# A change to a kernel

A Trainium2 kernel in Tile. Each change is traced through the code before it is run; then its result is given, and at the end why.

## The inputs

From the reference program:

~~~python
D_MODEL = 1024
BATCH = 1
SEQ = 256
DEPTH = 2
MEM_LEN = 256
POOL_WIDTH = 512
POOL_GROUPS = 4
POOL_WINDOWS = (2, 4, 8, 16)
POOL_GROUP_DIM = POOL_WIDTH // POOL_GROUPS
SGU_WIDTH = 512
SGU_GROUPS = 4
SGU_GROUP_DIM = SGU_WIDTH // SGU_GROUPS
CHUNK = 128
IN_COLS = POOL_WIDTH + 2 * SGU_WIDTH + 2 * D_MODEL
XATTN_HEADS = 4
XATTN_HEAD_DIM = D_MODEL // XATTN_HEADS
D_FF = 2816
N_EXPERTS = 8
TOP_K = 2
D_FF_EXPERT = 3584
N_DENSE = (DEPTH + 1) // 2
N_MOE = DEPTH // 2
EPS = 1e-6
kernel_name = "hybrid_pool_sgu_xattn_moe_trunk"
_drawn_inputs = setup_inputs
def setup_inputs(seed: int = 0) -> dict:
    key = jax.random.key(seed)
    ks = jax.random.split(key, 32)
    f32 = jnp.float32
    def nrm(k, shape, scale):
        return jax.random.normal(k, shape, f32) * scale
    def gain(k, shape):
        return 1.0 + 0.02 * jax.random.normal(k, shape, f32)
    return {
        "x": nrm(ks[0], (BATCH, SEQ, D_MODEL), 1.0),
        "mem": nrm(ks[1], (BATCH, MEM_LEN, D_MODEL), 1.0),
        "norm_mem": gain(ks[2], (D_MODEL,)),
        "norm_mix": gain(ks[3], (DEPTH, D_MODEL)),
        "w_in": nrm(ks[4], (DEPTH, D_MODEL, IN_COLS), D_MODEL ** -0.5),
        "pool_mix": nrm(ks[5], (DEPTH, POOL_GROUPS, POOL_GROUP_DIM, POOL_GROUP_DIM), POOL_GROUP_DIM ** -0.5),
        "pool_scale": 1.0 + 0.1 * jax.random.normal(ks[6], (DEPTH, POOL_WIDTH), f32),
        "sgu_ln_g": gain(ks[7], (DEPTH, SGU_WIDTH)),
        "sgu_ln_b": nrm(ks[8], (DEPTH, SGU_WIDTH), 0.02),
        "w_spatial": nrm(ks[9], (DEPTH, SGU_GROUPS, CHUNK, CHUNK), CHUNK ** -0.5),
        "b_spatial": 1.0 + 0.1 * jax.random.normal(ks[10], (DEPTH, SGU_GROUPS, CHUNK), f32),
        "w_branch_a": nrm(ks[11], (DEPTH, POOL_WIDTH, D_MODEL), POOL_WIDTH ** -0.5),
        "w_branch_b": nrm(ks[12], (DEPTH, SGU_WIDTH, D_MODEL), SGU_WIDTH ** -0.5),
        "w_out": nrm(ks[13], (DEPTH, D_MODEL, D_MODEL), D_MODEL ** -0.5),
        "norm_xattn": gain(ks[14], (DEPTH, D_MODEL)),
        "w_xq": nrm(ks[15], (DEPTH, D_MODEL, D_MODEL), D_MODEL ** -0.5),
        "w_xkv": nrm(ks[16], (DEPTH, D_MODEL, 2 * D_MODEL), D_MODEL ** -0.5),
        "w_xo": nrm(ks[17], (DEPTH, D_MODEL, D_MODEL), D_MODEL ** -0.5),
        "norm_ffn": gain(ks[18], (DEPTH, D_MODEL)),
        "w_ff_gu": nrm(ks[19], (N_DENSE, D_MODEL, 2 * D_FF), D_MODEL ** -0.5),
        "w_ff_down": nrm(ks[20], (N_DENSE, D_FF, D_MODEL), D_FF ** -0.5),
        "w_router": nrm(ks[21], (N_MOE, D_MODEL, N_EXPERTS), D_MODEL ** -0.5),
        "w_moe_gu": nrm(ks[22], (N_MOE, N_EXPERTS, D_MODEL, 2 * D_FF_EXPERT), D_MODEL ** -0.5),
        "w_moe_down": nrm(ks[23], (N_MOE, N_EXPERTS, D_FF_EXPERT, D_MODEL), D_FF_EXPERT ** -0.5),
        "norm_final": gain(ks[24], (D_MODEL,)),
    }
def setup_inputs(seed=0):
    import zlib
    import numpy as np
    out = dict(_drawn_inputs(seed))
    spreads = {}
    factors = {'norm_mem': 4.905,
     'sgu_ln_g': 4.553,
     'sgu_ln_b': 4.648,
     'norm_xattn': 8.0,
     'norm_final': 8.166,
     'norm_ffn': 2.996}
    for name, (base, spread) in spreads.items():
        noise = np.random.default_rng([zlib.crc32(name.encode()), seed]).standard_normal(out[name].shape)
        drawn = base * np.exp(spread * noise) if base else spread * noise
        out[name] = __import__('jax').numpy.asarray(drawn.astype(out[name].dtype))
    for name, factor in factors.items():
        out[name] = (out[name] * factor).astype(out[name].dtype)
    return out
~~~

## The kernel

This version passes the check below. Parts that the changes do not touch are left out, as marked.

~~~python
from contextlib import ExitStack
import numpy as np
import concourse.bass as bass
import concourse.tile as tile
from concourse import mybir
from concourse.bass import ds
from concourse._compat import with_exitstack
F32 = mybir.dt.float32
F32R = mybir.dt.float32r
I32 = mybir.dt.int32
U32 = mybir.dt.uint32
AF = mybir.ActivationFunctionType
ALU = mybir.AluOpType
AX = mybir.AxisListType
PSUM = bass.MemoryType.PSUM
D = 1024
T = 256
NT = 2
KB = 8
DEPTH = 2
HEADS = 4
D_FF = 2816
NE = 8
D_FE = 3584
EPS = 1e-6
WINDOWS = (2, 4, 8, 16)
BIG = 4096.0
NJ = D_FF // 256
EJ = D_FE // 512
EC = 6 * EJ
C_BAND = 0
C_FIRST = C_BAND + 512
C_OFF = C_FIRST + 512
C_END = C_OFF + 64
K_PART = 128
K_RANK = 129
K_LESS = 137
K_END = 145
S_WSP = 0
S_MIX = 512
S_END = 1024
S_LN = S_END
V_SCALE = 0
V_BSP = 4
V_END = 8
BACC = {"dynamic_dma_scratch_size": 1024}
LOOK_FIRST = 3
LOOK = 2
LOOK_PHASE = 2
SPARE = {15: "r8", 17: "w4"}
WEIGHT_BUFS = {"raw": 15, "whi": 4, "wlo": 4}
ACT_BUFS = {"w4": 2, "w2": 9, "r8": 4, "sel": 2}
SPLIT = ((0, 0), (0, 1), (1, 0))
RANK = (-1, 4, 0, 1, 5, 2, 6, 3)
NARROW = (1, 4, 6)
FEW = 4
LAST = ((0, 0, (0, 1)), (0, 1, (0, 1)), (1, 0, (0, 1)), (1, 1, (0,)), (1, 1, (1,)))
def nothing():
    pass
class Trunk:
    def __init__(self, ctx, tc, a, out):
        self.tc, self.nc, self.a, self.out = tc, tc.nc, a, out
        ep = ctx.enter_context
        self.cp = ep(tc.tile_pool(name="const", bufs=1))
        self.wp = Slots(ep(tc.tile_pool(name="weights", bufs=1)), WEIGHT_BUFS)
        self.ap = Slots(ep(tc.tile_pool(name="act", bufs=1)), ACT_BUFS)
        self.sp = ep(tc.tile_pool(name="small", bufs=4))
        self.pp = ep(tc.tile_pool(name="psum", bufs=8, space=PSUM))
        self.cst = self.cp.tile([128, K_END], F32, name="cst")
        self.x = [self.cp.tile([128, D], F32, name=f"x{t}") for t in range(NT)]
        self.pending = []
        self.fetched = None
        self.nhalf = self.cp.tile([128, NT], F32, name="nhalf")
        head = self.cp.tile([128, 128 + KB], F32, name="head")
        self.head, self.ident, self.mem_g = head, head[:, :128], head[:, 128:]
        self.scl = self.cp.tile([128, DEPTH * V_END], F32, name="scl")
        mem_r = self.cp.tile([128, NT], F32, name="mem_r")
        self.mem_r = [mem_r[:, t:t + 1] for t in range(NT)]
    def bank(self):
        return self.pp.tile([128, 512], F32, name="bank", tag="bank")
    def small(self, n, dt=F32):
        return self.sp.tile([128, n], dt, name=f"small{n}", tag=f"small{n}{dt}")
    def fetch(self, src, tag="raw"):
        if tag == "w4":
            raw = [self.ap.tile([128, 1024], F32, name="raw", tag=tag) for _ in range(2)]
            for h in range(2):
                self.fetched = self.nc.sync.dma_start(raw[h], src[:, h * 1024:(h + 1) * 1024])
            return raw
        raw = (self.wp if tag == "raw" else self.ap).tile([128, 2048], F32, name="raw", tag=tag)
        self.fetched = self.nc.sync.dma_start(raw, src)
        return [raw[:, :1024], raw[:, 1024:]]
    def half(self, r, pool=False):
        hi = self.wp.tile([128, 2, 512], F32R, name="whi")
        lo = self.wp.tile([128, 2, 512], F32R, name="wlo")
        h2 = hi.rearrange("p a b -> p (a b)")
        i = self.nc.scalar.activation(h2, r, AF.Copy)
        engine = self.nc.gpsimd if pool else self.nc.vector
        j = engine.tensor_tensor(lo.rearrange("p a b -> p (a b)"), r, h2.bitcast(F32), op=ALU.subtract)
        self.halved = i, j
        return hi, lo
    def weights(self, src):
        raw = self.fetch(src)
        return [self.half(raw[0]), self.half(raw[1])]
    def products(self, terms, first, last, late=None):
        mm = self.nc.tensor.matmul
        seen = set()
        for ps, a, w in terms:
            for v in a:
                mm(ps, v, w[0], start=first and id(ps) not in seen, stop=False)
                seen.add(id(ps))
        def low():
            left = [id(ps) for ps, _, _ in terms]
            for ps, a, w in terms:
                left.remove(id(ps))
                mm(ps, a[0], w[1], start=False, stop=last and id(ps) not in left)
        if late is None:
            low()
# ... lines 118 to 121 left out
    def split(self, hi, lo, src, engine=None):
        self.nc.scalar.activation(hi, src, AF.Copy)
        (engine or self.nc.vector).tensor_tensor(lo, src, hi.bitcast(F32), op=ALU.subtract)
    def accumulate(self, ps, lhs, halves, k0=0, first=True, last=True):
        for j, (hi, lo) in enumerate(halves):
            self.products([(ps, lhs(k0 + 2 * j + i), (hi[:, i], lo[:, i])) for i in range(2)],
                          first and j == 0, last and j == len(halves) - 1)
            if j == min(1, len(halves) - 1):
                self.flush()
        return ps
    def block(self, lhs, w, i, nchunk, ahead=None):
        stream = ahead or Stream(self, [w[c] for c in range(i * nchunk, (i + 1) * nchunk)])
        def one(t):
            return self.accumulate(self.bank(), lhs[t], stream.take(2 * nchunk))
        return [lambda: one(0), lambda: one(1)]
    def rstd(self, ms, r=None, n=1):
        v = self.small(n)
        self.nc.gpsimd.tensor_scalar_add(v, ms, EPS)
        r = self.small(n) if r is None else r
        self.nc.gpsimd.tensor_tensor(r, v, self.nhalf[:, :n], op=ALU.pow)
        return r
    def gain(self, row, g=None):
        g = self.wp.tile([128, 2048], F32, name="gain", tag="raw")[:, :D] if g is None else g
        with self.tc.issue_after(self.fetched.ins) if self.fetched else ExitStack():
            self.nc.sync.dma_start(g, bass.AP(tensor=row.tensor, offset=row.offset, ap=[[0, 128], [1, D]]))
        return g
    def rms(self, pool, x, g):
        nc = self.nc
        hn = pool.tile([128, D], F32, name="hn", tag="w4")
        ms = self.small(1)
        nc.scalar.activation(hn, x, AF.Square, scale=1.0 / 32.0, accum_out=ms)
        r = self.rstd(ms)
        nc.vector.scalar_tensor_tensor(hn, x, r, g, op0=ALU.mult, op1=ALU.mult)
        return hn
    def new_t(self, pool, tag="r8"):
        v = pool.tile([128, 2, KB, 128], F32R, name="tsplit", tag=tag)
        return v[:, 0], v[:, 1]
    def transpose_half(self, src, q, dst, scale=None):
        ps = self.bank()
        for i in range(4):
            k = 4 * q + i
            self.nc.tensor.transpose(ps[:, i * 128:(i + 1) * 128], src[:, k * 128:(k + 1) * 128], self.ident)
        h = dst[0][:, 4 * q:4 * q + 4].rearrange("p a b -> p (a b)")
        l = dst[1][:, 4 * q:4 * q + 4].rearrange("p a b -> p (a b)")
        if scale is None:
            self.split(h, l, ps)
        else:
            self.nc.scalar.activation(h, ps, AF.Copy, scale=scale)
            self.nc.vector.scalar_tensor_tensor(l, ps, scale, h.bitcast(F32), op0=ALU.mult, op1=ALU.subtract)
    def transposed(self, pool, src, tag="r8"):
        dst = self.new_t(pool, tag)
        for q in range(2):
            self.transpose_half(src, q, dst)
        return self.by_block(*dst)
    @staticmethod
    def by_block(hi, lo):
        return lambda k: (hi[:, k], lo[:, k])
    @staticmethod
    def by_cols(hi, lo, t):
        return lambda k: (hi[:, k, t * 128:(t + 1) * 128], lo[:, k, t * 128:(t + 1) * 128])
    def residual(self, ps, t, n):
        xs = self.x[t][:, n * 512:(n + 1) * 512]
        self.nc.vector.tensor_tensor(xs, xs, ps, op=ALU.add)
    def mixer_params(self, l):
        nc, a, P = self.nc, self.a, self.ap
        prm = self.wp.tile([128, 2048], F32, name="prm", tag="raw")
        nc.sync.dma_start(prm[:, :S_END], a["prm"][l])
        row = a["ln"][l]
        nc.sync.dma_start(prm[:, S_END:],
                          bass.AP(tensor=row.tensor, offset=row.offset, ap=[[0, 128], [1, 1024]]))
        wsp = P.tile([128, 4, 128], F32, name="wsp", tag="w2")
        nc.gpsimd.affine_select(wsp, prm[:, S_WSP:S_WSP + 512].rearrange("p (g t) -> p g t", g=4),
                                pattern=[[0, 4], [1, 128]], compare_op=ALU.is_ge, fill=0.0,
                                base=0, channel_multiplier=-1)
        return prm, wsp
    def mixer(self, l, h, m, ahead):
        nc, a, P = self.nc, self.a, self.ap
        w = a["w_in"][l]
        def act(ps, func, name, scale=1.0):
            s = P.tile([128, 512], F32, name=name, tag="w2")
            nc.scalar.activation(s, ps, func, scale=scale)
            return s
# ... lines 204 to 208 left out
        c = self.wp.tile([128, 2048], F32, name="bands", tag="raw")
# ... lines 210 to 226 left out
        asp = P.tile([128, 2, 4, T], F32R, name="asp", tag="r8")
# ... lines 228 to 270 left out
        last = self.block(h, w, 6, 2)
        gb.append([act(last[0](), AF.Tanh, "gate", 0.5)])
        ssp = P.tile([128, 2, 4, T], F32R, name="ssp", tag="r8")
# ... lines 274 to 283 left out
        def turn(t, q):
            if q == 0:
                mt.append(self.new_t(P))
            self.transpose_half(m[t], q, mt[t], 0.5)
# ... lines 288 to 305 left out
        def out(t, kh, ns=(0, 1), parts=(0, 1)):
            for n in ns:
                if (kh, n) not in halves:
                    halves[kh, n] = self.weights(w[2 * kh + n])
                if kh == 0:
                    ys[t, n] = self.bank()
                for i in parts:
                    self.accumulate(ys[t, n], lhs(t), halves[kh, n][i:i + 1], 4 * kh + 2 * i,
                                    kh == i == 0, kh == i == 1)
                if kh == 1 and 1 in parts:
                    self.residual(ys[t, n], t, n)
        return out
    def to_fp32_transposed(self, ps, dst, scale):
        s = self.ap.tile([128, 512], F32, name="td", tag="w2")
        self.nc.scalar.activation(s, ps, AF.Copy, scale=scale)
        def turn():
            pt = self.bank()
            for i in range(4):
                self.nc.tensor.transpose(pt[:, i * 128:(i + 1) * 128], s[:, i * 128:(i + 1) * 128], self.ident)
            self.split(*dst, pt.rearrange("p (a b) -> p a b", a=4))
        self.pending.append(turn)
    def flush(self):
        todo, self.pending = self.pending, []
        for f in todo:
            f()
    def keys(self, l, n, ahead=None, first=None):
        def one(t, f, then):
            ps = f() if first is None or t else first
            then()
            if (n, t) == (0, 0):
                self.kt = [self.wp.tile([128, KB, 256], F32R, name="kt", tag="raw") for _ in range(2)]
            self.to_fp32_transposed(ps, [k[:, 4 * n:4 * n + 4, t * 128:(t + 1) * 128] for k in self.kt], self.mem_r[t])
        fs = self.block(self.mem_t, self.a["w_xkv"][l], n, 2, ahead)
        return [lambda then=nothing: one(0, fs[0], then), lambda then=nothing: one(1, fs[1], then)]
    def values(self, l, n):
        def one(t, f, then):
            ps = f()
            then()
            if (n, t) == (0, 0):
                self.v = [self.wp.tile([128, NT, D], F32R, name="v", tag="raw") for _ in range(2)]
            hi, lo = [v[:, t, n * 512:(n + 1) * 512] for v in self.v]
            self.nc.scalar.activation(hi, ps, AF.Copy, scale=self.mem_r[t])
            self.nc.vector.scalar_tensor_tensor(lo, ps, self.mem_r[t], hi.bitcast(F32), op0=ALU.mult, op1=ALU.subtract)
        fs = self.block(self.mem_t, self.a["w_xkv"][l], 2 + n, 2)
        return [lambda then=nothing: one(0, fs[0], then), lambda then=nothing: one(1, fs[1], then)]
    def attend(self, q, hp, prs):
        nc, P = self.nc, self.ap
        s = P.tile([128, 512], F32, name="td", tag="w2")
# ... lines 354 to 358 left out
        qt = [P.tile([128, 4, 128], F32R, name="qt", tag="w2") for _ in range(2)]
# ... lines 360 to 372 left out
        pr = P.tile([128, 512], F32, name="pr", tag="w2")
# ... lines 374 to 384 left out
    def mix_values(self, hp, prs, ot):
        nc, P = self.nc, self.ap
        prt = []
        for i in range(2):
# ... lines 389 to 393 left out
            prt.append([P.tile([128, 2, T], F32R, name="prt", tag="w2") for _ in range(2)])
# ... lines 395 to 407 left out
    def attention(self, l, h, fill, ahead, rest=False):
        a, P = self.a, self.ap
        fill = list(fill)
        ot, ch, prs = [], {}, [[], []]
        def start(hp, t, f):
            ps = f()
            ch[hp, t] = self.attend(ps, hp, prs[hp])
            next(ch[hp, t])
        def step(*which):
            for c in which:
                next(ch[c])
        def filler():
            if fill:
                fill.pop(0)()
        q0 = self.block(h, a["w_xq"][l], 0, 2, ahead)
        q1 = self.block(h, a["w_xq"][l], 1, 2)
        out = self.out_proj(lambda t: self.by_cols(*ot, t), a["w_xo"][l])
        start(0, 0, q0[0])
        start(0, 1, q0[1])
        step((0, 0))
        start(1, 0, q1[0])
        step((0, 0), (0, 1))
        start(1, 1, q1[1])
        step((0, 1), (1, 0))
        ot += [P.tile([128, KB, T], F32R, name="ot", tag="r8") for _ in range(2)]
        mix = [self.mix_values(hp, prs[hp], ot) for hp in range(2)]
        filler()
        next(mix[0])
        step((1, 0), (1, 1))
        filler()
        while len(fill) > 1:
            filler()
        next(mix[0])
        step((1, 1))
        filler()
        out(0, 0)
        next(mix[1])
        out(1, 0)
        next(mix[1])
        if not rest:
            for n in range(2):
                out(0, 1, (n,))
                out(1, 1, (n,))
            return
        out(0, 1)
        return lambda *which: out(1, 1, *which)
    def gate(self, pool, g, u, n):
        s = pool.tile([128, n * 128], F32, name="sg", tag="w2")
        self.nc.scalar.activation(s, g, AF.Silu)
        self.nc.vector.tensor_tensor(s, s, u, op=ALU.mult)
        return s
    def turn(self, pool, s, n):
        ps = self.bank()
        for i in range(n):
            self.nc.tensor.transpose(ps[:, i * 128:(i + 1) * 128], s[:, i * 128:(i + 1) * 128], self.ident)
        hi = pool.tile([128, n, 128], F32R, name="hghi", tag="w2")
        lo = pool.tile([128, n, 128], F32R, name="hglo", tag="w2")
        self.split(hi.rearrange("p a b -> p (a b)"), lo.rearrange("p a b -> p (a b)"), ps[:, :n * 128])
        return hi, lo
    def dense_ffn(self, l, h, ahead):
        a, P = self.a, self.ap
        y = [[self.bank() for _ in range(2)] for _ in range(NT)]
        def down(j, hg):
            halves = self.weights(a["w_ff_down"][l // 2][j])
            for t in range(NT):
                for i, (hi, lo) in enumerate(halves):
                    self.products([(y[t][n], (hg[t][0][:, i], hg[t][1][:, i]), (hi[:, n], lo[:, n])) for n in range(2)],
                                  j == 0 and i == 0, j == NJ - 1 and i == 1)
                if j == NJ - 1:
                    for n in range(2):
                        self.residual(y[t][n], t, n)
# ... lines 479 to 490 left out
    def moe(self, l, last):
        nc, tc, a, P = self.nc, self.tc, self.a, self.ap
# ... lines 493 to 495 left out
        wg = P.tile([128, KB * NE + KB], F32, name="wr", tag="w2")
# ... lines 497 to 500 left out
        tri = P.tile([128, 2, 128], F32R, name="tri", tag="w2")
# ... lines 502 to 504 left out
        xs = [P.tile([128, D], F32, name="xs", tag="w4") for _ in range(NT)]
        g = self.gain(a["norm_ffn"][l], xs[1])
        htd = [P.tile([128, 2, D], F32R, name="htd", tag="r8") for _ in range(NT)]
        rs = P.tile([128, NT], F32, name="rs")
        rs = [rs[:, t:t + 1] for t in range(NT)]
        ms = [self.small(1) for _ in range(NT)]
        route = P.tile([128, NT, 4 * NE], F32, name="route", tag="w2")
        mx = [route[:, t, :NE] for t in range(NT)]
        ix = [P.tile([128, NE], U32, name=f"ix{t}") for t in range(NT)]
        fx = [route[:, t, NE:NE + 2] for t in range(NT)]
        oh = [route[:, t, 2 * NE:].rearrange("p (a e) -> p a e", a=2) for t in range(NT)]
        mask = [P.tile([128, NE], F32R, name=f"mask{t}") for t in range(NT)]
        table, placed = [P.tile([128, 6, NE], F32, name=n) for n in ("table", "placed")]
        pos, comb = [table[:, t] for t in range(NT)], [table[:, NT + t] for t in range(NT)]
        count = P.tile([128, 1 + NE], I32, name="count")
        base = table[:, 2 * NT + 1]
        shift = P.tile([128, 128], F32R, name="shift")
        nc.vector.tensor_scalar(shift, iota, self.cst[:, K_PART:K_PART + 1], -64.0, op0=ALU.subtract, op1=ALU.is_equal)
        hts = P.tile([128, NT, KB, 128], F32, name="ht", tag="r8")
        def scaled(t, n):
            cs = slice(n * 512, (n + 1) * 512)
            nc.vector.tensor_tensor(xs[t][:, cs], self.x[t][:, cs], g[:, cs], op=ALU.mult)
        def factor(t):
            nc.scalar.activation(htd[t][:, 0], self.x[t], AF.Square, scale=1.0 / 32.0, accum_out=ms[t])
            self.rstd(ms[t], rs[t])
        def high(t):
            nc.scalar.activation(htd[t][:, 0], xs[t], AF.Copy, scale=rs[t])
        def low(t, cs=slice(0, D)):
            nc.vector.scalar_tensor_tensor(htd[t][:, 1, cs], xs[t][:, cs], rs[t], htd[t][:, 0, cs].bitcast(F32),
                                           op0=ALU.mult, op1=ALU.subtract)
        def flip(t, q, scalar):
            ps = self.bank()
            for i in range(4):
                k = 4 * q + i
                nc.tensor.transpose(ps[:, i * 128:(i + 1) * 128], self.x[t][:, k * 128:(k + 1) * 128], self.ident)
            hq = hts[:, t, 4 * q:4 * q + 4].rearrange("p a b -> p (a b)")
            if scalar:
                nc.scalar.activation(hq, ps, AF.Copy)
            else:
                nc.vector.tensor_copy(hq, ps)
        def logits(t, ps, q):
            for k in range(4 * q, 4 * q + 4):
                nc.tensor.matmul(ps[:, :8 * NE], hts[:, t, k], wr[:, k, None, :].to_broadcast([128, 8, NE]),
                                 start=k == 0, stop=k == KB - 1)
        def top(t, ps):
            nc.vector.max(mx[t], ps[:, :NE])
            nc.vector.max_index(ix[t], mx[t], ps[:, :NE])
            nc.vector.tensor_copy(fx[t], ix[t][:, 0:2])
            nc.vector.tensor_tensor(oh[t], iota[:, None, :NE].to_broadcast([128, 2, NE]),
                                    fx[t][:, :, None].to_broadcast([128, 2, NE]), op=ALU.is_equal)
            nc.vector.tensor_tensor(mask[t], oh[t][:, 0], oh[t][:, 1], op=ALU.add)
            nc.vector.tensor_scalar(pos[t], mask[t].bitcast(F32), -BIG, BIG, op0=ALU.mult, op1=ALU.add)
        def place(t, ps):
            nc.vector.tensor_tensor(pos[t], pos[t], ps[:, :NE], op=ALU.add)
        def choose(pcol, places=(0,)):
            s = P.tile([128, len(places), 128], F32R, name="sel")
            for i, p in enumerate(places):
                if p in NARROW:
                    nc.vector.tensor_scalar(s[:, i].rearrange("p (a b) -> p a b", a=2),
                                            iota[:, None, :64].to_broadcast([128, 2, 64]), pcol[:, i:i + 1], None,
                                            op0=ALU.is_equal)
                else:
                    nc.vector.tensor_scalar(s[:, i], iota, pcol[:, i:i + 1], None, op0=ALU.is_equal)
            return s
        def spans(places):
            if places[0] in NARROW:
                return [slice(0, 64), slice(64, 192)], slice(64, 256)
            ends = [128 * i + (64 if p in NARROW else 128) for i, p in enumerate(places)]
            return [slice(128 * i, e) for i, e in enumerate(ends)], slice(0, ends[-1])
        def collect(ps, ks, t, v, sel, places=(0,)):
            w = 512 // len(ks)
            cols = spans(places)[1]
            moving = sel.rearrange("p n s -> p (n s)")[:, cols]
            for i, k in enumerate(ks):
                nc.tensor.matmul(ps[:, i * w:i * w + cols.stop - cols.start], htd[t][:, v, k * 128:(k + 1) * 128],
                                 moving, start=t == 0 and i == 0, stop=t == NT - 1 and i == len(ks) - 1)
        def gathered(ps, ks, v, xg, places=(0,)):
            p = ps.rearrange("p (k c) -> p k c", k=len(ks))
            for x, cols in zip(xg, spans(places)[0]):
                dst = x[v][:, ks[0]:ks[-1] + 1] if len(x) == 2 else x[0][:, ks[0]:ks[-1] + 1, 64 * v:64 * v + 64]
                if v == 0:
                    nc.scalar.activation(dst, p[:, :, cols], AF.Copy)
                else:
                    nc.vector.tensor_copy(dst, p[:, :, cols])
        def slot_tiles(places):
            res = []
            for p in places:
                if p in NARROW:
                    res.append([P.tile([128, KB, 128], F32R, name="xg", tag="w4")])
                else:
                    x = P.tile([128, 2, KB, 128], F32R, name="xg", tag="r8")
                    res.append([x[:, v] for v in range(2)])
            return res
        def slots(sel, n):
            ps = self.bank()
            for e in range(n):
                for t in range(NT):
                    o = (NT * e + t) * 128
                    nc.tensor.transpose(ps[:, o:o + 128], sel[t][:, e].bitcast(F32), self.ident)
            st = P.tile([128, n, T], F32R, name="selt", tag="w2")
            nc.vector.tensor_copy(st, ps[:, :n * T].rearrange("p (n t) -> p n t", n=n))
            return [st[:, e] for e in range(n)]
        def prepare(places, res):
            p0 = places[0]
            sel = [choose(placed[:, t, p0:p0 + len(places)], places) for t in range(NT)]
            yield
            yield
            xg = slot_tiles(places)
            yield from gather(sel, xg, places)
            res += zip(xg, [[st] for st in slots(sel, len(places))])
        def gather(sel, xg, places=(0,)):
            n = len(xg)
            for k in range(0, KB, 4 // n):
                ks = list(range(k, k + 4 // n))
                for v in range(2):
                    ps = self.bank()
                    for t in range(NT):
                        collect(ps, ks, t, v, sel[t], places)
                    gathered(ps, ks, v, xg, places)
                    yield
        def up(src, j, xg):
            g = self.accumulate(self.bank(), xg, self.weights(src(6 * j)) + self.weights(src(6 * j + 1)))
            u = self.accumulate(self.bank(), xg, self.weights(src(6 * j + 2)) + self.weights(src(6 * j + 3)))
            return self.gate(P, g, u, 4)
        def down(src, j, hg, y):
            halves = self.weights(src(6 * j + 4)) + self.weights(src(6 * j + 5))
            for i, (hi, lo) in enumerate(halves):
                self.products([(y[n], (hg[0][:, i], hg[1][:, i]), (hi[:, n], lo[:, n])) for n in range(2)],
                              j == 0 and i == 0, j == EJ - 1 and i == 3)
        def scatter(y, st, ccol, n, whole=False):
            ys = []
            if whole:
                st = st.bitcast(F32)
            def parts():
                for _ in range(1 if whole else 2):
                    ys.append(P.tile([128, 512], F32 if whole else F32R, name="ysplit", tag="w2"))
                if whole:
                    nc.scalar.activation(ys[0], y[n], AF.Copy)
                else:
                    self.split(ys[0], ys[1], y[n])
            def add(t):
                ps = self.bank()
                for v in range(len(ys)):
                    nc.tensor.matmul(ps, st[:, t * 128:(t + 1) * 128], ys[v], start=v == 0, stop=v == len(ys) - 1)
                x = self.x[t][:, n * 512:(n + 1) * 512]
                nc.vector.scalar_tensor_tensor(x, ps, ccol[t], x, op0=ALU.mult, op1=ALU.add)
            return [parts] + [lambda t=t: add(t) for t in range(NT)]
        def scatter_all(y, st, ccol):
            fs = [scatter(y, st, ccol, n) for n in range(2)]
            for i in range(1 + NT):
                for f in fs:
                    f[i]()
        def down_last(srcs, hg, late, y, st, ccol):
            srcs = [s.rearrange("p (i n c) -> p i n c", i=2, n=2) for s in srcs]
            raws = [self.wp.tile([128, 4, 512], F32, name="raw", tag="raw") for _ in range(2)]
            for n, c, i in LAST:
                nc.sync.dma_start(raws[n][:, 2 * c + i[0]:2 * c + i[-1] + 1], srcs[c][:, i[0]:i[-1] + 1, n])
            w = [[], []]
            def part(n, m, engine=None):
                k = len(w[n])
                hi, lo = [self.wp.tile([128, m, 512], F32R, name=v) for v in ("whi", "wlo")]
                self.split(hi, lo, raws[n][:, k:k + m], engine)
                w[n] += [(hi[:, i], lo[:, i]) for i in range(m)]
            def mul(n, *ks):
                self.products([(y[n], (hg[0][:, k], hg[1][:, k]), w[n][k]) for k in ks], False, ks[-1] == 3, late)
            fs = [scatter(y, st[0], ccol, n, n == 1) for n in range(2)]
            part(0, 2)
            part(0, 2)
            mul(0, 0, 1)
            part(1, 2)
            mul(0, 2, 3)
            part(1, 1, nc.gpsimd)
            part(1, 1)
            mul(1, 0, 1)
            fs[0][0]()
            mul(1, 2)
            mul(1, 3)
            late[0]()
            fs[0][1]()
            fs[1][0]()
            fs[0][2]()
            self.finish_squares(0)
            for f in fs[1][1:]:
                f()
            self.finish_squares(1)
            self.finish_rows()
        def gates():
# ... lines 692 to 712 left out
            more = P.tile([128, m, m], F32, name="more", tag="w2")
# ... lines 714 to 717 left out
            at = P.tile([128, m, m], F32, name="at", tag="w2")
# ... lines 719 to 721 left out
            each = P.tile([128, 6, m, m], F32, name="each", tag="w2")
            nc.vector.tensor_tensor(each, at[:, None].to_broadcast([128, 6, m, m]),
                                    table[:, :, None, 1:].to_broadcast([128, 6, m, m]), op=ALU.mult)
            nc.vector.tensor_reduce(placed[:, :, 1:], each, axis=AX.X, op=ALU.add)
            nc.vector.tensor_copy(placed[:, :, 0], table[:, :, 0])
            yield
            nc.vector.tensor_scalar(base[:, 1:], rank, float(FEW), -64.0, op0=ALU.is_ge, op1=ALU.mult)
            nc.vector.memset(base[:, :1], 0.0)
            used, most = self.small(NE), self.small(1)
            nc.vector.tensor_tensor(used, placed[:, 2 * NT], self.cst[:, K_LESS:K_LESS + NE], op=ALU.add)
            nc.vector.tensor_reduce(most, used, axis=AX.X, op=ALU.max)
            nc.vector.tensor_copy(count[:, :1], most)
            nc.vector.tensor_copy(count[:, 1:], placed[:, 2 * NT + 1])
        steps = [(p, j) for p in range(NE) for j in range(EJ)]
        order = []
        for i, (p, j) in enumerate(steps):
            order += [(p, 6 * j + c) for c in range(4)]
            if i:
                p, j = steps[i - 1]
                order += [(p, 6 * j + c) for c in (4, 5)]
        first = []
        def chunk(p, c):
            if p == 0:
                return w_moe[c]
            if not first:
                first.extend(nc.values_load(count[0:1, 1 + q:2 + q], engines=[mybir.EngineType.SP], min_val=0,
                                            max_val=(NE - 1) * EC) for q in range(1, NE))
            return w_moe[ds(first[p - 1] + c, 1)].rearrange("a p c -> p (a c)")
        with tc.manual_schedule(engines={mybir.EngineType.DVE, mybir.EngineType.Activation}):
            feed = Stream(self, [lambda o=o: chunk(*o) for o in order], LOOK_FIRST, spare=SPARE, tail=True)
            scaled(0, 0)
            scaled(0, 1)
            factor(0)
            last((0,))
            flip(0, 0, True)
            flip(0, 1, False)
# ... lines 758 to 760 left out
            feed.take(2, True)
            last((1,), (0,))
            lg = [self.bank() for _ in range(NT)]
            logits(0, lg[0], 0)
            logits(0, lg[0], 1)
            top(0, lg[0])
            last((1,), (1,))
            flip(1, 0, True)
            pp = [self.bank() for _ in range(NT)]
# ... lines 770 to 772 left out
            flip(1, 1, True)
            sel = [choose(pos[0][:, 0:1])]
            scaled(1, 1)
            low(0)
# ... lines 777 to 780 left out
            for k, v, ps in bank[:3]:
                collect(ps, range(k, k + 4), 0, v, sel[0])
            top(1, lg[1])
            feed.take(3, True)
            nc.tensor.matmul(pp[1][:, :NE], tri, mask[1], start=False, stop=True)
            for k, v, ps in bank[3:]:
                collect(ps, range(k, k + 4), 0, v, sel[0])
            place(1, pp[1])
            sel.append(choose(pos[1][:, 0:1]))
            high(1)
            xg = slot_tiles((0,))
# ... lines 792 to 809 left out
        with tc.If(n > 128):
            for _ in self.finish_start():
                pass
            with tc.For_i(0, NE, 1) as e:
                src = lambda i: w_moe[ds(e * EC + i, 1)].rearrange("a p c -> p (a c)")
                for more in range(2):
                    pc, cc = [], []
                    for t in range(NT):
# ... lines 818 to 823 left out
                        nc.vector.tensor_copy(c1, comb[t][:, ds(e, 1)])
                        pc.append(p1)
                        cc.append(c1)
                    sel = [choose(p) for p in pc]
                    st = slots(sel, 1)[0]
                    xg = slot_tiles((0,))
                    for _ in gather(sel, xg):
                        pass
                    xg = self.by_block(*xg[0])
                    y = [self.bank() for _ in range(2)]
                    for j in range(EJ):
                        down(src, j, self.turn(P, up(src, j, xg), 4), y)
                    scatter_all(y, st, cc)
# ... lines 837 to 839 left out
    def experts(self, feed, steps, xg, st, prepare, scatter, gate, placed, shift, down_last, end):
        P, nc = self.ap, self.nc
        nxt = [(xg, [])]
        nxt_st = nxt[0][1]
        aside = [lambda: nxt_st.extend(st())]
        late = []
        def work(terms, first, last, late=None):
            hi, lo = feed.next()
            self.products([t(hi, lo) for t in terms], first, last, late)
            if aside:
                f = aside[0]
                if callable(f):
                    aside.pop(0)()
                elif next(f, self) is self:
                    aside.pop(0)
        def project(ps, x, then=nothing):
            for i in range(4):
                work([lambda hi, lo, k=k: (ps, [v[:, 2 * i + k] for v in x], (hi[:, k], lo[:, k])) for k in range(2)],
                     i == 0, i == 3)
                if i == 1:
                    then()
            return ps
        def down(j, hg, y, part, late=None):
            for i in part:
                work([lambda hi, lo, n=n: (y[n], [v[:, i] for v in hg], (hi[:, n], lo[:, n])) for n in range(2)],
                     j == 0 and i == 0, j == EJ - 1 and i == 3, late)
        def folding(ps):
            low = P.tile([128, 512], F32R, name="fold", tag="w2")
            nc.scalar.activation(low, ps, AF.Copy)
            return lambda: nc.tensor.matmul(ps, shift, low, start=False, stop=True, skip_group_check=True)
        def wide(s, hg):
            hg += self.turn(P, s, 4)
        def narrow(s, hg):
            ps = self.bank()
            for i in range(4):
                nc.tensor.transpose(ps[:, i * 128:(i + 1) * 128], s[:, i * 128:(i + 1) * 128], self.ident)
            both = P.tile([128, 4, 128], F32R, name="hg", tag="w2")
            p = ps.rearrange("p (a b) -> p a b", a=4)
            self.split(both[:, :, :64], both[:, :, 64:], p[:, :, :64])
            hg.append(both)
        last = None
        for e, j in steps:
            few = e in NARROW
            if j == 0:
                cur = nxt.pop(0)
                feed.look = LOOK if e else LOOK_FIRST
            x = cur[0]
            s = P.tile([128, 512], F32, name="sg", tag="w2")
            hg = []
            g = project(self.bank(), x)
            if few:
                fold = folding(g)
                def folded(g=g, s=s, fold=fold):
                    fold()
                    nc.scalar.activation(s, g, AF.Silu)
                u = project(self.bank(), x, folded)
                fold = folding(u)
            else:
                nc.scalar.activation(s, g, AF.Silu)
                u = project(self.bank(), x)
                nc.vector.tensor_tensor(s, s, u, op=ALU.mult)
            if last:
                down(*last, range(0, 2))
                if few:
                    fold()
                    nc.vector.tensor_tensor(s, s, u, op=ALU.mult)
                else:
                    wide(s, hg)
                down(*last, range(2, 4), late if (e, j) == (NE - 1, EJ - 1) else None)
                if few:
                    narrow(s, hg)
            else:
                aside += [nothing] * 2 + [lambda s=s, hg=hg: wide(s, hg)]
            if j == 0:
                if last:
                    aside += self.scattering(scatter, *ends)
                y = [self.bank() for _ in range(2)]
                ends = y, cur[1], [placed[:, NT + t, e:e + 1] for t in range(NT)]
            if (e, j) == (0, 1):
                aside.append(gate)
            if j == (2 if e else 4) and e % 2 == 0 and e + 1 < NE:
                aside.append(prepare(range(e + 1, min(e + 3, NE)), nxt))
            if (e, j) == (NE - 1, 2):
                aside.append(self.finish_start())
            last = j, hg, y
        down_last(end(), hg, late, *ends)
    def scattering(self, scatter, y, st, ccol):
        fs = [scatter(y, st[0], ccol, n) for n in range(2)]
        res = [fs[0][0], fs[1][0]]
        for f in fs[0][1:] + fs[1][1:]:
            res += [f, nothing, nothing]
        return res
    def finish_start(self):
        nc, P = self.nc, self.ap
        self.g = P.tile([128, D], F32, name="gain", tag="w4")
        row = P.tile([1, D], F32, name="row", tag="w4")
        nc.sync.dma_start(row, self.a["norm_final"].rearrange("(a d) -> a d", a=1))
        ones = P.tile([1, 128], F32R, name="ones", tag="sel")
        nc.vector.tensor_scalar(ones, self.cst[0:1, :128], 0.0, None, op0=ALU.is_ge)
        xg = P.tile([128, NT, D], F32, name="xg", tag="r8")
        self.xg = [xg[:, t] for t in range(NT)]
        self.ms = [self.small(NT) for _ in range(2)]
        yield
        for n in range(2):
            cs = slice(n * 512, (n + 1) * 512)
            hi, lo = [P.tile([1, 512], F32R, name="grow", tag="w2") for _ in range(2)]
            self.split(hi, lo, row[:, cs], nc.gpsimd)
            yield
            yield
            ps = self.bank()
            nc.tensor.matmul(ps, ones, hi, start=True, stop=False)
            nc.tensor.matmul(ps, ones, lo, start=False, stop=True)
            nc.scalar.activation(self.g[:, cs], ps, AF.Copy)
            yield
    def finish_squares(self, n):
        nc = self.nc
        cs = slice(n * 512, (n + 1) * 512)
        for t in range(NT):
            sq = self.ap.tile([128, 512], F32, name="sq", tag="w2")
            nc.scalar.activation(sq, self.x[t][:, cs], AF.Square, scale=1.0 / 32.0, accum_out=self.ms[n][:, t:t + 1])
            if n == 0:
                nc.gpsimd.tensor_tensor(self.xg[t][:, cs], self.x[t][:, cs], self.g[:, cs], op=ALU.mult)
# ... lines 962 to 975 left out
    def run(self):
        self.nc.vector.memset(self.nhalf, -0.5)
        self.layers()
    def load(self):
        nc, a, P = self.nc, self.a, self.ap
        nc.sync.dma_start(self.head, a["head"])
        mem = P.tile([128, NT, D], F32, name="mem", tag="r8")
        mg = P.tile([128, NT, D], F32, name="mg", tag="r8")
        ms = [mem[:, t] for t in range(NT)]
        nc.sync.dma_start(ms[0], a["mem"][:128])
        raw = self.wp.tile([128, 2048], F32, name="raw", tag="raw")
        raw = [[raw[:, :1024], raw[:, 1024:]]]
# ... lines 988 to 993 left out
        def factor(t):
            v = self.small(1)
            nc.scalar.activation(mg[:, t], ms[t], AF.Square, scale=1.0 / 32.0, accum_out=v)
            self.rstd(v, self.mem_r[t])
        def turn(t, q):
            ps = self.bank()
            for i in range(4):
                k = 4 * q + i
                nc.tensor.transpose(ps[:, i * 128:(i + 1) * 128], ms[t][:, k * 128:(k + 1) * 128], self.ident)
            f = mg[:, t, q * 512:(q + 1) * 512]
            nc.vector.tensor_tensor(f.rearrange("p (a b) -> p a b", a=4), ps.rearrange("p (a b) -> p a b", a=4),
                                    self.mem_g[:, 4 * q:4 * q + 4, None].to_broadcast([128, 4, 128]), op=ALU.mult)
            h, l = [d[:, 4 * q:4 * q + 4].rearrange("p a b -> p (a b)") for d in dst[t]]
            return lambda: self.split(h, l, f)
        with self.tc.manual_schedule(engines={mybir.EngineType.DVE, mybir.EngineType.Activation}):
            factor(0)
            fs = [turn(0, 0), turn(0, 1)]
            fs[0]()
            halves = [self.half(raw[0][0])]
            fs[1]()
            halves.append(self.half(raw[0][1]))
            ps = self.accumulate(self.bank(), self.mem_t[0], halves, 0, True, False)
            factor(1)
            halves.append(self.half(raw[1][0]))
            halves.append(self.half(raw[1][1]))
            fs = [turn(1, 0), turn(1, 1)]
            fs[0]()
# ... lines 1021 to 1025 left out
    def normed(self, row, fill, ahead=None):
        g = self.gain(row)
        hn = [self.rms(self.ap, x, g) for x in self.x]
        res = []
        with ExitStack() as order:
            def split_ahead():
                ahead.take(LOOK_PHASE)
                for i in self.halved:
                    order.enter_context(self.tc.issue_after(i.ins))
            for t in range(NT):
                if t < len(fill):
                    fill[t](split_ahead if t == len(fill) - 1 and ahead else nothing)
                res.append(self.transposed(self.ap, hn[t]))
        return res, hn
    def layers(self):
        nc, a = self.nc, self.a
# ... lines 1042 to 1046 left out
        def ahead(w):
            return Stream(self, [w[0], w[1]])
# ... lines 1049 to 1052 left out
        h, _ = self.normed(a["norm_xattn"][0], k[0, 1], s)
        self.attention(0, h, v[0, 0] + v[0, 1], s)
        s = ahead(a["w_ff_gu"][0])
        h, _ = self.normed(a["norm_ffn"][0], k[1, 0], s)
        self.dense_ffn(0, h, s)
        s = ahead(a["w_in"][1])
        h, m = self.normed(a["norm_mix"][1], k[1, 1], s)
        self.mixer(1, h, m, s)
        s = ahead(a["w_xq"][1])
        h, _ = self.normed(a["norm_xattn"][1], v[1, 0], s)
        self.moe(1, self.attention(1, h, v[1, 1], s, True))
class Stream:
    def __init__(self, trunk=None, chunks=(), look=0, got=(), spare={}, tail=False):
        self.trunk, self.got, self.raw = trunk, list(got), None
        self.look, self.tail, self.used = look, tail, 0
        self.todo = [(c, h, spare.get(i, "raw")) for i, c in enumerate(chunks) for h in range(2)]
    def take(self, n, pool=False):
        while len(self.got) < n:
            src, h, tag = self.todo.pop(0)
            if h == 0:
                self.raw = self.trunk.fetch(src() if callable(src) else src, tag)
            self.got.append(self.trunk.half(self.raw[h], pool or self.tail and not self.todo))
        return self.got[:n]
    def next(self):
        self.used += 1
        ahead = min(self.used + self.look, len(self.got) + len(self.todo))
        return self.take(ahead)[self.used - 1]
class Slots:
    def __init__(self, pool, bufs):
        self.pool, self.bufs = pool, bufs
    def tile(self, shape, dt, name=None, tag=None):
        return self.pool.tile(shape, dt, name=name, tag=tag or name, bufs=self.bufs.get(tag or name, 1))
@with_exitstack
def trunk_kernel(ctx: ExitStack, tc: tile.TileContext, a, out: bass.AP):
    Trunk(ctx, tc, a, out).run()
def _moving(w):
    k, n = w.shape
    return w.reshape(k // 512, 4, 128, n // 512, 512).transpose(3, 0, 2, 1, 4).reshape(-1, 128, 2048)
def _moving_k(w):
    k, n = w.shape
    return w.reshape(k // 512, 4, 128, n // 512, 512).transpose(0, 3, 2, 1, 4).reshape(-1, 128, 2048)
def _rows(w):
    return w.reshape(w.shape[0] // 256, 2, 128, D).transpose(0, 2, 1, 3).reshape(-1, 128, 2048)
def _bands():
    c = np.zeros((128, C_END), np.float32)
    t = np.arange(T)
    for g, w in enumerate(WINDOWS):
        lag = t[None, :] - t[:, None]
        band = np.where((lag >= 0) & (lag < w), np.float32(1.0) / np.minimum(t + 1, w).astype(np.float32)[None, :],
                        np.float32(0.0))
        band = (band - np.eye(T)).astype(np.float32)
        c[:, C_BAND + g * 128:C_BAND + (g + 1) * 128] = band[128:, 128:]
        c[:, C_FIRST + g * 128:C_FIRST + (g + 1) * 128] = band[:128, :128]
        c[:, C_OFF + g * 16:C_OFF + (g + 1) * 16] = band[:128, 128:144]
    return c
def _counts():
    i = np.arange(128, dtype=np.float32)
    less = [64.0 if p in NARROW else 0.0 for p in range(NE)]
    row = np.concatenate([i, [0.0], RANK, less]).astype(np.float32)
    c = np.tile(row, (128, 1))
    c[:, K_PART] = i
    return c
def _layout(i):
    i = {k: np.asarray(v) for k, v in i.items()}
    r = {"x": i["x"][0], "mem": i["mem"][0], "cst": _counts(), "bands": _bands(), "norm_final": i["norm_final"],
         "head": np.concatenate([np.eye(128, dtype=np.float32), i["norm_mem"].reshape(KB, 128).T], axis=1)}
    for n in ("norm_mix", "norm_xattn", "norm_ffn"):
        r[n] = i[n]
# ... lines 1121 to 1148 left out
def kernel(**inputs):
# ... lines 1150 to 1153 left out
    for name, arr in _layout(inputs).items():
        arrays[f"in_{name}"] = arr
        aps[name] = nc.dram_tensor(f"in_{name}", arr.shape, mybir.dt.from_np(arr.dtype), kind="ExternalInput").ap()
    out = nc.dram_tensor("out", (T, D), F32, kind="ExternalOutput").ap()
# ... lines 1158 to 1162 left out
~~~

## The check

Each version is built for the chip and then run in the instruction-level simulator with its race detector on. The run must end, and the outputs must be finite and agree with the reference within bounds. A version can fail by a data race, a semaphore race, a deadlock, NaN or inf, wrong values, a read of memory that it has not written, or a refusal by the build. The simulator fills memory that was never written with NaN and refuses most reads of bytes that still belong to an earlier tile. Tile gives a tile its slot at its first write; tiles of one tag take their slots in the order in which the code first writes them, while other ready work may be reordered; a deadlock over slots is found when the kernel is built. The race detector takes semaphore waits and drains, with what follows from them, as order. Queue order serves between TensorE's matmuls and transposes, except in the row-tile case below; on another engine it does not order a compute instruction's write after an earlier compute instruction's read, whatever the distance. It also counts as data races, when nothing orders them, two engines on one PSUM bank and 32-partition quadrant, reads included; two matmuls from different row tiles of one tiling mode into one bank and quadrant; and two Pool instructions in which different Q7 cores both read or both write the same 16 partitions, the cores being counted from each operand's start partition. A wait on an engine's compute instruction covers its earlier compute instructions. Most reads of SBUF or PSUM bytes last written under another tensor's name are refused, padding included.

## Change 1, to the kernel above

~~~diff
--- before.py
+++ after.py
@@ -47,13 +47,15 @@
 LOOK_FIRST = 3
 LOOK = 2
 LOOK_PHASE = 2
-SPARE = {15: "r8", 17: "w4"}
+SPARE = {15: "r8"}
 WEIGHT_BUFS = {"raw": 15, "whi": 4, "wlo": 4}
 ACT_BUFS = {"w4": 2, "w2": 9, "r8": 4, "sel": 2}
 SPLIT = ((0, 0), (0, 1), (1, 0))
-RANK = (-1, 4, 0, 1, 5, 2, 6, 3)
-NARROW = (1, 4, 6)
+RANK = (-1, 4, 0, 5, 1, 6, 2, 3)
+NARROW = (1, 3, 5)
 FEW = 4
+LAG = 3
+AHEAD = {(0, 0): (1,), (0, 4): (2, 3), (2, 3): (4, 5), (4, 3): (6, 7)}
 LAST = ((0, 0, (0, 1)), (0, 1, (0, 1)), (1, 0, (0, 1)), (1, 1, (0,)), (1, 1, (1,)))
 def nothing():
     pass
@@ -567,7 +569,7 @@
                     nc.vector.tensor_scalar(s[:, i], iota, pcol[:, i:i + 1], None, op0=ALU.is_equal)
             return s
         def spans(places):
-            if places[0] in NARROW:
+            if places[0] in NARROW and len(places) > 1:
                 return [slice(0, 64), slice(64, 192)], slice(64, 256)
             ends = [128 * i + (64 if p in NARROW else 128) for i, p in enumerate(places)]
             return [slice(128 * i, e) for i, e in enumerate(ends)], slice(0, ends[-1])
@@ -732,7 +734,7 @@
             nc.vector.tensor_reduce(most, used, axis=AX.X, op=ALU.max)
             nc.vector.tensor_copy(count[:, :1], most)
             nc.vector.tensor_copy(count[:, 1:], placed[:, 2 * NT + 1])
-        steps = [(p, j) for p in range(NE) for j in range(EJ)]
+        steps = braided()
         order = []
         for i, (p, j) in enumerate(steps):
             order += [(p, 6 * j + c) for c in range(4)]
@@ -877,13 +879,14 @@
             p = ps.rearrange("p (a b) -> p a b", a=4)
             self.split(both[:, :, :64], both[:, :, 64:], p[:, :, :64])
             hg.append(both)
-        last = None
+        last, held, done = None, {}, None
         for e, j in steps:
             few = e in NARROW
             if j == 0:
-                cur = nxt.pop(0)
+                x, back = nxt.pop(0)
+                held[e] = x, [], (back, [placed[:, NT + t, e:e + 1] for t in range(NT)])
                 feed.look = LOOK if e else LOOK_FIRST
-            x = cur[0]
+            x, y, ends = held[e]
             s = P.tile([128, 512], F32, name="sg", tag="w2")
             hg = []
             g = project(self.bank(), x)
@@ -910,19 +913,19 @@
                     narrow(s, hg)
             else:
                 aside += [nothing] * 2 + [lambda s=s, hg=hg: wide(s, hg)]
+            if done:
+                aside += self.scattering(scatter, *done)
+            done = (y, *ends) if j == EJ - 1 else None
             if j == 0:
-                if last:
-                    aside += self.scattering(scatter, *ends)
-                y = [self.bank() for _ in range(2)]
-                ends = y, cur[1], [placed[:, NT + t, e:e + 1] for t in range(NT)]
-            if (e, j) == (0, 1):
+                y += [self.bank() for _ in range(2)]
+            if (e, j) == (0, 0):
                 aside.append(gate)
-            if j == (2 if e else 4) and e % 2 == 0 and e + 1 < NE:
-                aside.append(prepare(range(e + 1, min(e + 3, NE)), nxt))
+            if (e, j) in AHEAD:
+                aside.append(prepare(AHEAD[e, j], nxt))
             if (e, j) == (NE - 1, 2):
                 aside.append(self.finish_start())
             last = j, hg, y
-        down_last(end(), hg, late, *ends)
+        down_last(end(), hg, late, *done)
     def scattering(self, scatter, y, st, ccol):
         fs = [scatter(y, st[0], ccol, n) for n in range(2)]
         res = [fs[0][0], fs[1][0]]
@@ -1061,6 +1064,12 @@
         s = ahead(a["w_xq"][1])
         h, _ = self.normed(a["norm_xattn"][1], v[1, 0], s)
         self.moe(1, self.attention(1, h, v[1, 1], s, True))
+def braided():
+    a, b, rest = [[(p, j) for p in ps for j in range(EJ)] for ps in ((0, 2, 4), (1, 3, 5), (6, 7))]
+    res = a[:LAG]
+    for i in range(len(b)):
+        res += [b[i]] + a[i + LAG:i + LAG + 1]
+    return res + rest
 class Stream:
     def __init__(self, trunk=None, chunks=(), look=0, got=(), spare={}, tail=False):
         self.trunk, self.got, self.raw = trunk, list(got), None
~~~

### Trace

1. The hunks, in order.
 - Constants: `SPARE` loses entry 17 (tag "w4"). `RANK` and `NARROW` are permuted to (1, 3, 5). `LAG` and `AHEAD` are new.
 - `spans`: the leading-narrow form now needs more than one place.
 - `steps`: `braided()` replaces the plain order, which also drives `order` for the weight feed.
 - `experts`: `held`, `done` and per-expert `y`, `x`, `ends`; scatter queued one step after an expert's last step; `gate` queued at (0,0); `prepare` driven by `AHEAD`. This touches tags "r8", "w4", "w2", "sel" and the PSUM banks.
 - `braided` itself: three lists, `a` for places 0, 2, 4, `b` for 1, 3, 5, `rest` for 6, 7.

2. `braided` by hand, with `EJ` = 7. `a` and `b` have 21 entries each.
 - Start: (0,0) (0,1) (0,2) (1,0) (0,3) (1,1) (0,4) (1,2) (0,5) (1,3) (0,6) (1,4) (2,0).
 - Middle: (1,6) (2,2) (3,0) (2,3) (3,1).
 - Late: (3,6) (4,2) (5,0) (4,3) (5,1) (4,4) (5,2) (4,5) (5,3) (4,6) (5,4) (5,5) (5,6) (6,0) and on to (7,6).
 - The slice `a[i + LAG:i + LAG + 1]` is empty from i = 18, so all 56 steps appear once. Places first appear as 0, 1, 2, ..., 7, the order in which `nxt` is filled.

3. `RANK` against `NARROW`. Places 1, 3, 5 carry ranks 4, 5, 6, and `FEW` = 4 gives the -64 base to rank 4 and above. `K_LESS` is built from `NARROW`, so the table follows. The three small experts still sit on the narrow places.

4. `spans((1,))`. Without the new condition it would return two slices for one place. Now `ends` = [64], giving [0:64] and 0:64, within the 128 columns per k of `collect`. For (2, 3): ends 128 and 192 in w = 256. For (6, 7): 128 and 256, exactly 256. All fit the bank's 512 columns.

5. Is `placed` ready for `prepare((1,))`, and `count` for the SP loads? After (0,0), 8 `work` calls are spent and `aside` holds nothing, nothing, wide, gate, prepare. Calls 9 to 11 spend the first three, so the gate starts at call 12. Chunk 16 is the first of place 1 (4 + 6 + 6); its half is number 33, taken at call 30 with a look of 3. The gate has calls 12 to 29 for its pieces. `prepare((1,))` takes 7 calls (two bare yields, four gather yields, the end) and must end by call 32, before `nxt.pop(0)` at (1,0). Gate pieces plus 7 must be at most 21. Part of `gates` is left out, so its exact yield count is unseen; 14 pieces would still fit, and the printed part shows only one yield.

6. `held` and `done`. At j == 0 `y` is an empty list, filled by `y += ...` on the same list object, and `down` of that step runs one step later, so it sees two banks. `done = (y, *ends)` unpacks to `y, back, ccol`, matching `scattering(scatter, y, st, ccol)`. It is queued after the next step's `down(*last, ...)`, so the last accumulation precedes `parts`. For place 0, `back` is `nxt_st`, extended at call 1. At the end `done` belongs to (7,6). No fault there.

7. PSUM. Two experts open at once hold four `y` banks of 8, leaving four for g, u, transposes and gathers. At (2,0) place 2's pair joins while place 0's pair waits only for its two `parts`, queued at (1,4). Each bank is a separate tile, so no two groups share one.

8. Tag "w4", 2 slots: narrow `xg` 1, then 3, then 5. `xg` 5 is first written after (2,3), and (1,6) comes before (2,2), so slot 1's readers are all earlier. `finish_start` at (7,2) needs both, after (5,6). The dropped `SPARE` entry removes the weight tiles that would have competed at chunk 17. This tag closes.

9. Tag "r8", 4 slots. `htd` takes two, and `collect` reads both in every gather, so they live until the last `prepare` ends. `ht` dies after the logits. The wide `xg` tiles are [128, 2, KB, 128], one slot each; the wide places are now 0, 2, 4, 6, 7. Does the count hold at each `prepare`?
 - The chunk-15 raw, `SPARE[15]`: `htd` twice, `xg` 0, and it: 4. It is taken by halves 31 and 32, long before place 2.
 - (2, 3), queued at the end of (0,4): `htd` twice, `xg` 0 (used to (0,6)), `xg` 2: 4. It fits.
 - (4, 5), queued at (2,3): `xg` 0 is dead, so `htd` twice, `xg` 2, `xg` 4: 4. It fits.
 - (6, 7), queued at (4,3): both places are wide. `xg` 2 is dead after (2,6), but `xg` 4 is read by `project` until (4,6). `htd` twice, `xg` 4, `xg` 6, `xg` 7: 5 tiles for 4 slots.

10. When is the fifth tile first written? Scatter of place 3 (14 items) is queued at the end of (4,2); (5,0) spends 12 and (4,3) the other 2. So `prepare((6, 7))` starts with (5,1). Its calls 1 and 2 are the bare yields; call 3 runs `slot_tiles` and the first `gathered`, which loops `for x, cols in zip(xg, ...)` and with v == 0 writes both `xg` 6 and `xg` 7 by `nc.scalar.activation(dst, ...)`. Could a slot come from `htd`? No: the later `collect` calls of this gather still read both tiles, and the write precedes the gather's other evacuations on ScalarE.

11. Could `xg` 4 be released while that write waits? Its remaining readers are the matmuls of (4,4), (4,5) and (4,6). They need weights from `half`, whose high part is `self.nc.scalar.activation(h2, r, AF.Copy)`, traced later than the blocked copy. The region is under `tc.manual_schedule` with Activation listed, so those copies stay behind it. The feed's look is 2 halves, far short of three more interleaved steps, and `whi` has only 4 slots. Even `Silu` of (5,1) follows on ScalarE. The Trainium skill's PSUM page also says the ScalarE queue is strict FIFO. The cycle is: `xg` 7's write waits for `xg` 4's release; the release waits for matmuls at (4,4) to (4,6); those wait for ScalarE copies behind `xg` 7's write.

12. Did the old order meet this? Its pairs were (1, 2), (3, 4), (5, 6) and then 7 alone, each with one wide tile beside the current one, so the peak was 4. The new last pair has two wide places while place 4 is still running, which is new.

13. Weighing. Indices, shapes, scatter hand-over, PSUM and "w4" close on printed lines. The gate's timing rests partly on left-out lines but has slack. The "r8" shortage does not depend on data or schedule: five tiles must be live in four slots with ScalarE's order fixed. The forecast is a deadlock over slots, found when the kernel is built, at the first write of place 7's `xg`.

Verdict before the run: it deadlocks (chance of passing: 5 in 100).

### Result

The version deadlocked.

~~~text
DeadlockException: Deadlock detected!
Tile xg_10447 (needed by I-10454, InstActivation from kernel.py::588) is waiting for a slot of tag 'r8' of pool 'act' (bufs=4); all of that tag's slots are held by htd_5325, htd_5326, xg_10446, xg_8412.
Tile bank_10483 (needed by I-10484, InstMatmult from kernel.py::581) is waiting for a slot of tag 'bank' (without tag= or offset=, a tile's tag is its name) of pool 'psum' (bufs=8); all of that tag's slots are held by bank_10270, bank_10271, bank_10411, bank_10448, bank_10463, bank_10472, bank_9563, bank_9564.
Tile raw_10835 (needed by I-10836, InstDMACopy from kernel.py::92) is waiting for a slot of tag 'raw' (without tag= or offset=, a tile's tag is its name) of pool 'weights' (bufs=15); all of that tag's slots are held by raw_10436, raw_10473, raw_10507, raw_10541, raw_10579, raw_10618, raw_10640, raw_10664, raw_10686, raw_10709, raw_10736, raw_10756, raw_10774, raw_10795, raw_10815.
If the tiles on a line above must be live at the same time, raise bufs= for their tag or give some of them another tag.
  line 1167, in kernel: with tile.TileContext(nc) as tc:
~~~

## Trying a fix

Steps 9 to 11 found it: xg_10447 is place 7's tile, refused because htd_5325, htd_5326, xg_10446 (place 6) and xg_8412 (place 4) fill `r8`. Preparing (6, 7) must follow place 4's last projection; keying it at (4, 6) supplies that without another slot.

~~~diff
--- before.py
+++ after.py
@@ -56,5 +56,5 @@
 FEW = 4
 LAG = 3
-AHEAD = {(0, 0): (1,), (0, 4): (2, 3), (2, 3): (4, 5), (4, 3): (6, 7)}
+AHEAD = {(0, 0): (1,), (0, 4): (2, 3), (2, 3): (4, 5), (4, 6): (6, 7)}
 LAST = ((0, 0, (0, 1)), (0, 1, (0, 1)), (1, 0, (0, 1)), (1, 1, (0,)), (1, 1, (1,)))
 def nothing():
~~~

At the end of (4, 6) every read of place 4's `xg` is already traced, so `r8` needs four slots: two `htd`, places 6 and 7. The prepare takes 11 calls; (5, 4) alone gives 12, before the pop at (6, 0). Place 4's scatter queues only after that. By count `w2` peaks at 9 of 9 around (6, 1), and banks look sufficient; a tight slot count or an earlier hidden fault is the remaining risk. Chance of passing: 83 in 100.

The patched version passed the check.

The run confirms that four `r8` slots suffice once the pair waits for (4, 6); it ran in the simulator, not on a chip. The pass shows that the nine `w2` slots also serve, not that the peak is 9. The patch cures the fault by moving this prepare from the calls of (5, 1) to those of (5, 4). "Preparing (6, 7) must follow" holds for the pair with four slots; place 6 alone still fitted at (4, 3). No other printed `AHEAD` entry needs mending.

## Why change 1 failed

A tile's first write needs a free slot of its tag, and a slot is freed by the last use of the tile that holds it. When, for every slot of the tag, that last use depends on later instructions of an engine whose order is fixed, and the waiting write stands ahead of them on that engine, neither can proceed. That Activation keeps its order is read from `engines=` under `manual_schedule`; the call of `experts` itself stands in left-out lines. Before the change, each prepared pair held one wide place.

On a chip. The build stops while the instructions are being ordered, so no program exists and nothing reaches a chip.

The trace in hindsight. One clause of step 9 is false: the `htd` tiles do not end with the last `prepare`, because the `gather` under `tc.If(n > 128)` reads them through `collect` as well. They are live at `(6, 7)` either way, so the count there stands. Steps 9 to 11 decided it. Recounts hold: 14 scatter items, 12 spent in (5,0) and 2 in (4,3), so `prepare` starts in (5,1). Step 12 rightly names the protection before. Step 5 rested on the left-out part of `gates`; the patched version keeps the same braid and the same entry for place 1 and passes, so that doubt closes.

To carry over. When a change reorders or pairs work prepared ahead, count for each preparation the tiles of every tag still live then, sources and the running consumer included, against `bufs`. If the count exceeds it, check whether the engine doing the waiting write must also serve the holder's remaining readers.
